# A change to a kernel

A Trainium2 kernel in raw Bass. Each change is traced through the code before it is run; then its result is given, and at the end why.

## The inputs

From the reference program:

~~~python
D_MODEL = 1024
BATCH = 1
SEQ = 256
DEPTH = 2
CHUNK = 64
N_A_LAYERS = DEPTH // 2
N_B_LAYERS = DEPTH - N_A_LAYERS
HEAD_DIM = 64
MIX_WIDTH = D_MODEL
MEM_HEADS = 4
MEM_WIDTH = MEM_HEADS * HEAD_DIM
MIXER_WIDTH = MIX_WIDTH - MEM_WIDTH
POOL_WINDOWS = (2, 4, 8, 16)
POOL_GROUPS = len(POOL_WINDOWS)
POOL_GROUP_WIDTH = MIXER_WIDTH // POOL_GROUPS
ATTN_HEADS = MIXER_WIDTH // HEAD_DIM
KV_HEADS = 4
GQA_GROUP = ATTN_HEADS // KV_HEADS
WINDOW = 128
WINDOW_CHUNKS = WINDOW // CHUNK
ROT_DIM = HEAD_DIM // 4
ROPE_THETA = 500000.0
D_FF = ((8 * D_MODEL // 3 + 127) // 128) * 128
N_MEM = 256
EPS = 1e-6
NEG_INF = -1e30
kernel_name = 'hybrid_pool_swa_sink_yoco_encoder'
_drawn_inputs = setup_inputs
def setup_inputs(seed: int = 0) -> dict:
    key = jax.random.key(seed)
    ks = jax.random.split(key, 26)
    def nrm(k, shape, fan_in):
        return jax.random.normal(k, shape, jnp.float32) * (fan_in ** -0.5)
    def gain(k, shape):
        return 1.0 + 0.05 * jax.random.normal(k, shape, jnp.float32)
    start = jax.random.randint(ks[2], (BATCH, 1), 0, 4096, dtype=jnp.int32) * CHUNK
    positions = (start + jnp.arange(SEQ, dtype=jnp.int32)[None, :]).astype(jnp.int32)
    return {
        'x': jax.random.normal(ks[0], (BATCH, SEQ, D_MODEL), jnp.float32),
        'mem': jax.random.normal(ks[1], (BATCH, N_MEM, D_MODEL), jnp.float32),
        'positions': positions,
        'ffn1_norm': gain(ks[3], (DEPTH, D_MODEL)),
        'ffn1_w_gate_up': nrm(ks[4], (DEPTH, D_MODEL, 2 * D_FF), D_MODEL),
        'ffn1_w_down': nrm(ks[5], (DEPTH, D_FF, D_MODEL), D_FF),
        'mix_norm': gain(ks[6], (DEPTH, D_MODEL)),
        'w_in': nrm(ks[7], (DEPTH, D_MODEL, MIX_WIDTH), D_MODEL),
        'w_out': nrm(ks[8], (DEPTH, MIX_WIDTH, D_MODEL), MIX_WIDTH),
        'pool_w': nrm(ks[9], (N_A_LAYERS, POOL_GROUPS, POOL_GROUP_WIDTH, POOL_GROUP_WIDTH), POOL_GROUP_WIDTH),
        'pool_scale': gain(ks[10], (N_A_LAYERS, MIXER_WIDTH)),
        'attn_q_norm': gain(ks[11], (N_B_LAYERS, HEAD_DIM)),
        'attn_sinks': 0.5 * jax.random.normal(ks[12], (N_B_LAYERS, ATTN_HEADS), jnp.float32),
        'kv_norm': gain(ks[13], (D_MODEL,)),
        'w_kv': nrm(ks[14], (D_MODEL, 2 * KV_HEADS * HEAD_DIM), D_MODEL),
        'k_norm': gain(ks[15], (HEAD_DIM,)),
        'mem_norm': gain(ks[16], (DEPTH, D_MODEL)),
        'w_mem_kv': nrm(ks[17], (DEPTH, D_MODEL, 2 * MEM_WIDTH), D_MODEL),
        'mem_q_norm': gain(ks[18], (DEPTH, HEAD_DIM)),
        'mem_k_norm': gain(ks[19], (DEPTH, HEAD_DIM)),
        'ffn2_norm': gain(ks[20], (DEPTH, D_MODEL)),
        'ffn2_w_gate_up': nrm(ks[21], (DEPTH, D_MODEL, 2 * D_FF), D_MODEL),
        'ffn2_w_down': nrm(ks[22], (DEPTH, D_FF, D_MODEL), D_FF),
    }
def setup_inputs(seed=0):
    import zlib
    import numpy as np
    out = dict(_drawn_inputs(seed))
    spreads = {}
    factors = {'attn_q_norm': 8.0,
     'attn_sinks': 8.0,
     'kv_norm': 7.912,
     'k_norm': 8.0,
     'mem_norm': 8.0,
     'mem_q_norm': 8.0,
     'mem_k_norm': 8.0}
    for name, (base, spread) in spreads.items():
        noise = np.random.default_rng([zlib.crc32(name.encode()), seed]).standard_normal(out[name].shape)
        drawn = base * np.exp(spread * noise) if base else spread * noise
        out[name] = __import__('jax').numpy.asarray(drawn.astype(out[name].dtype))
    for name, factor in factors.items():
        out[name] = (out[name] * factor).astype(out[name].dtype)
    return out
~~~

## The kernel

This version passes the check below. Parts that the changes do not touch are left out, as marked.

~~~python
from contextlib import ExitStack
import numpy as np
import concourse.bass as bass
from concourse import mybir
F32 = mybir.dt.float32
F32R = mybir.dt.float32r
I32 = mybir.dt.int32
ALU = mybir.AluOpType
ACT = mybir.ActivationFunctionType
AX = mybir.AxisListType
P = 128
D = 1024
S = 256
NT = S // P
KC = D // P
FF = ((8 * D // 3 + 127) // 128) * 128
FB = 256
STEPS = FF // FB
HD = 64
MIXER = 768
# ... lines 21 to 29 left out
ROT = HD // 4
RH = ROT // 2
EPS = 1e-6
# ... lines 33 to 39 stand in the diff
TR_BANK = 6
KV_BANK = GU_BANK + 2
def two_pi_parts():
# ... lines 43 to 81 left out
GAINS = 9
FIRST_GAINS = 2
WEIGHT_GAIN = {"mkv0": 2, "mkv1": 3}
# ... lines 85 to 91 stand in the diff
HEADNORMS = ["mk0", "mq0", "k1", "mk1", "qa1", "qm1"]
HEADSUMS = ["mk0", "mq0", "k1", ("qa1", 0), ("qa1", 1), "mk1", ("qm1", 0), ("qm1", 1)]
HEADREADY = ["k1", "mk1"]
HEADTS = [("mq0", 7, 1), ("mk1", 1, 3)]
# ... lines 96 to 98 left out
          ("band", 0, 0, 8, P), ("band", 1, 0, 8, P), ("band", 0, 8, 4, P), ("mem", 0, 0, MEMH, 2 * P),
          ("band", 1, 8, 4, P), ("mem", 1, 0, MEMH, 2 * P)]
LAYER_ROUNDS = [(0, 2), (2, 8)]
ACT_COPIED = (2, 5, 6, 7)
Z_ORDER = [(0, 1), (0, 0), (1, 0), (1, 1)]
ROUND_BANK = (6, 4, 4, 6, 4, 6, 4, 6)
TURN_BANK = {("H0", 0, 1): 0, ("H0", 1, 1): 2,
          ("Y1", 0, 0): 0, ("Y1", 0, 1): 3, ("Y1", 1, 0): 2, ("Y1", 1, 1): 7}
SMALL_LOADS = 31
BLOCK = 32
BLOCKS = P // BLOCK
EARLY = max(WINDOWS)
POOL_CHUNKS = MIXER // P
POOL_BANKS = ((4, 4), (5, 3), (1, 1), (0, 2))
# ... lines 113 to 116 left out
POOL_OUT_BANK = (SUM_BANK + 2, SUM_BANK, SUM_BANK + 3, GU_BANK + 1, SUM_BANK + 1, GU_BANK + 3)
SOFT = 1024
def shape_constants():
    ident = np.eye(P, dtype=np.float32)
# ... lines 121 to 132 left out
    return {
        "c_ident": ident,
# ... lines 135 to 139 left out
def encoder_kernel(nc, a, out):
    with ExitStack() as ctx:
        def sb(name, shape, dt=F32):
            return ctx.enter_context(nc.sbuf_tensor(name, shape, dt))
        def sem(name):
            return ctx.enter_context(nc.semaphore(name))
        ps = ctx.enter_context(nc.psum_tensor("ps", [P, 8, 512], F32))
# ... lines 147 to 157 left out
        both = sb("mainT", [P, KC, 2, S], F32R)
        tr_hi = {n: sb(f"{n}T_hi", [P, KC, S], F32R) for n in ("side", "y")}
        tr_lo = {n: sb(f"{n}T_lo", [P, KC, S], F32R) for n in ("side", "y")}
# ... lines 161 to 185 left out
        gain_rows = [pT[0:FIRST_GAINS * KC, 0, 0:P], pT[0:(GAINS - FIRST_GAINS) * KC, 0, P:2 * P]]
# ... lines 187 to 191 left out
        ident = sb("ident", [P, P])
# ... lines 193 to 214 left out
        warm = probs[:, 0, 0:256].bitcast(mybir.dt.bfloat16)
        gain_col = sb("gain_col", [P, FIRST_GAINS * KC + 2 * BLOCK])
        table_scratch = gain_col[:, FIRST_GAINS * KC + 2 * BLOCK - 1:]
        x_landed = [sem(f"x_landed{t}") for t in range(NT)]
# ... lines 219 to 229 left out
        first_landed = [sem(f"first_landed{k}") for k in range(KC)]
        first_x_landed = [sem(f"first_x_landed{t}") for t in range(NT)]
        second_x_landed = sem("second_x_landed")
# ... lines 233 to 238 stand in the diff
        hi_ready = [sem(f"hi_ready{s}") for s in range(SLOTS)]
        lo_ready = [sem(f"lo_ready{s}") for s in range(SLOTS)]
        weights_used = [sem(f"weights_used{s}") for s in range(SLOTS)]
        row_summed = sem("row_summed")
        row_scaled = sem("row_scaled")
        turned = [[sem(f"turned{t}{b}") for b in range(2)] for t in range(NT)]
        scaled = [[sem(f"scaled{t}{b}") for b in range(2)] for t in range(NT)]
        split_hi = [[sem(f"split_hi{t}{b}") for b in range(2)] for t in range(NT)]
        split_lo = [[sem(f"split_lo{t}{b}") for b in range(2)] for t in range(NT)]
# ... lines 248 to 260 left out
        h_ready = [[sem(f"h_ready{t}{b}") for b in range(2)] for t in range(NT)]
# ... lines 262 to 266 left out
        warm_ready = sem("warm_ready")
# ... lines 268 to 310 left out
        def sum_of(eng, r, t, b):
# ... lines 312 to 317 left out
            elif t == 0:
# ... lines 319 to 321 left out
        def half(w, b):
            return w[:, 2 * b:2 * b + 2, :]
        def split_no(name):
# ... lines 325 to 335 stand in the diff
            g = SPLIT_GAIN["H0"] * KC + k
            return gain_col[:, g:g + 1]
        def scaled_view(t, b):
            return z[:, t, b * 512:(b + 1) * 512].rearrange("p (k t) -> p k t", k=4)
        def row_scale(name, t):
            c = SUMS.index(name) * NT + t
            return row_rs[:, c:c + 1]
        def row_scaled_no(name, t):
            return SUMS.index(name) * NT + t + 1
# ... lines 345 to 349 left out
        def query_no(n, t):
            return QUERIES.index((n, t)) + 1
        def head_no(name):
            return HEADSUMS.index(name) + 1
        def turn_bank(name, t, b):
            return TURN_BANK.get((name, t, b), SUM_BANK + 2 * t + b)
        def turned_view(name, t, b):
            if name == "M":
                return mem_turned[b][:, :, t * P:(t + 1) * P]
            return ps[:, turn_bank(name, t, b), :].rearrange("p (k t) -> p k t", k=4)
# ... lines 360 to 362 left out
        def score_view(r):
            kind, t, h0, nh, width = ROUNDS[r]
            bank = ROUND_BANK[r]
            return ps[:, bank:bank + 2, 0:nh // 2 * width].rearrange("p w (q k) -> p w q k", k=width)
        def scale_view(r):
            kind, t, h0, nh, width = ROUNDS[r]
            if r < LAYER_ROUNDS[0][1]:
                return head_rs[:, HEADNORMS.index("mq0"), t * MEMH:(t + 1) * MEMH]
            if h0 == 0 and kind == "band":
                return head_rs[:, HEADNORMS.index("qa1"), 8 * t:8 * t + 8]
            first = 8 * t + (4 if kind == "mem" else 0)
            return head_rs[:, HEADNORMS.index("qm1"), first:first + 4]
# ... lines 375 to 396 left out
        def z_bank(l, t, n):
            return (SUM_BANK + t + 2 * (1 - n)) if l == 0 else (GU_BANK if n == 0 else SUM_BANK + 2) + t
# ... lines 399 to 401 left out
        def _(sp):
# ... lines 403 to 441 left out
            def load_first(k):
                sp.dma_start(w_raw[FIRST_UNIT[k // 4][0]][:, k % 4, :].rearrange("p (j f) -> p j f", j=2),
                             w_gu["ffn0"][:, k, :, 0:FB]).then_inc(first_landed[k], 16)
            def load_x(t, b):
                sp.dma_start(h[:, t, b * 512:(b + 1) * 512],
                             x_dram[:, t, b * 512:(b + 1) * 512]).then_inc(x_landed[t], 16)
            for t in range(NT):
                sp.dma_start(h[:, t, 0:256], x_dram[:, t, 0:256]).then_inc(first_x_landed[t], 16)
            load_first(0)
            load_first(1)
# ... lines 452 to 459 stand in the diff
                sp.wait_ge(memory_keys_turned, 1)
                for i in range(BLOCKS):
                    for j in range(BLOCKS // 2):
# ... lines 463 to 484 left out
            for t, b in ((0, 0), (0, 1), (1, 0)):
                sp.wait_ge(h_ready[t][b], 6)
                sp.dma_start(out_dram[:, t, b * 512:(b + 1) * 512],
                             h[:, t, b * 512:(b + 1) * 512]).then_inc(out_landed, 16)
            for e in range(2):
                sp.wait_ge(h_ready[1][1], 6 + e)
                cols = slice(512 + e * 256, 512 + (e + 1) * 256)
                sp.dma_start(out_dram[:, 1, cols], h[:, 1, cols]).then_inc(out_landed, 16)
            sp.wait_ge(out_landed, 16 * (2 * NT + 1))
        @block.gpsimd
        def _(pool):
# ... lines 496 to 500 left out
            def row_roots(name):
                for t in range(NT):
                    c = SUMS.index(name) * NT + t
# ... lines 504 to 507 left out
            def head_roots(entry):
                name, t = (entry, None) if isinstance(entry, str) else entry
                x = HEADNORMS.index(name)
                cols = slice(0, 8) if t is None else slice(8 * t, 8 * t + 8)
                pool.wait_ge(head_summed, head_no(entry))
                share, eps = (1.0, EPS * HD) if "q" in name else (1.0 / HD, EPS)
# ... lines 514 to 520 stand in the diff
            nc.gpsimd.memset(head_gain_col[0:ROT, 4:5], 1.0).then_inc(ones_ready, 1)
            pool.wait_ge(ones_ready, 3)
            nc.gpsimd.memset(head_gain_col[HD:HD + ROT, 2:3], 1.0).then_inc(ones_ready, 1)
            nc.gpsimd.memset(head_gain_col[HD:HD + ROT, 4:5], 1.0).then_inc(ones_ready, 1)
# ... lines 525 to 556 left out
            for name, first, n in GAIN_ROWS[1:]:
                src = a[name].rearrange("l (k p) -> (l k) p", p=P) if n == 2 else a[name].rearrange("(k p) -> k p", p=P)
                row = (first - FIRST_GAINS) * KC
                pool.dma_start(gain_rows[1][row:row + n * KC, :], src).then_inc(gains_landed[1], 16)
            row_roots("H0")
            assert len(small) == SMALL_LOADS
            mem_tokens = a["mem"][0].rearrange("(i f) c -> f i c", f=BLOCK)
            for e in range((SMALL_LOADS + 3) // 4):
# ... lines 565 to 567 left out
                if e < KC // 2:
                    for k in (2 * e, 2 * e + 1):
                        for q in range(BLOCKS):
                            cols = slice(k * P + q * BLOCK, k * P + (q + 1) * BLOCK)
                            pool.dma_start(mem_blocks[q * BLOCK:(q + 1) * BLOCK, k, :].rearrange("f (i c) -> f i c", c=BLOCK),
                                           mem_tokens[:, :, cols]).then_inc(mem_blocks_landed, 16)
            row_roots("M")
            row_roots("H2")
# ... lines 576 to 587 left out
            row_roots("H3")
            row_roots("H45")
            head_roots("k1")
            pool.wait_ge(head_ready, HEADREADY.index("k1") + 1)
# ... lines 592 to 599 left out
            row_roots("H7")
# ... lines 601 to 605 left out
            row_roots("H8")
        @block.scalar
        def _(act):
            def high(stage, unit, j, halves=(0, 1), turn=0):
                s, c = unit
                landings = 32 if s == UNIT["ffn0", 1][0] else 0
                for b in halves:
# ... lines 613 to 617 left out
                    else:
                        for kk in (2 * b, 2 * b + 1):
                            g = WEIGHT_GAIN[stage] * KC + 4 * j + kk
                            ins = nc.scalar.activation(w_hi[s][:, kk, :], w_raw[s][:, kk, :], ACT.Copy,
                                                       scale=gain_col[:, g:g + 1])
                    ins.then_inc(hi_ready[s], 1)
            def high_first(k):
                s, _ = FIRST_UNIT[k // 4]
                act.wait_ge(first_landed[k], 16)
                nc.scalar.copy(w_hi[s][:, k % 4, :], w_raw[s][:, k % 4, :]).then_inc(hi_ready[s] if k % 2 else first_hi, 1)
# ... lines 628 to 637 left out
            def row_sum(name, t):
                src = ycat if name == "M" else h
                c = SUMS.index(name) * NT + t
                if name == "M":
                    act.wait_ge(mem_landed, 16)
                elif name == "H0":
                    act.wait_ge(first_x_landed[t], 16)
                    act.wait_ge(second_x_landed, 16)
                    act.wait_ge(x_landed[t], 16)
                else:
                    act.wait_ge(h_ready[t][0], STEP_OF[name])
                    act.wait_ge(h_ready[t][1], STEP_OF[name])
                if c > 0:
                    act.wait_ge(row_summed, c)
                nc.scalar.activation(squares, src[:, t, :], ACT.Square,
# ... lines 653 to 659 stand in the diff
                    src = turned_view(name, t, b)
                elif name == "Y1":
                    act.wait_ge(o_done, 2 * (LAYER_ROUNDS[1][0] + (t if b == 0 else 3 + 2 * t) + 1))
                    src = turned_view(name, t, b)
                else:
                    act.wait_ge(turned[t][b], turn_no(name))
                    src = turned_view(name, t, b)
                nc.scalar.copy(tr_hi[SPLIT_INTO.get(name, "main")][:, 4 * b:4 * b + 4, t * P:(t + 1) * P],
                               src).then_inc(split_hi[t][b], 1)
            def parts(f, c, fb):
                if fb == 0:
                    act.wait_ge(gu_done, f * STEPS + c + 1)
                elif isinstance(c, int) and (f, c) == (0, 0):
# ... lines 673 to 678 left out
                nc.scalar.copy(gate_up_f[:, :, fb, :],
                               ps[:, GU_BANK + 2 * fb:GU_BANK + 2 * fb + 2, S:2 * S]).then_inc(parts_copied, 1)
# ... lines 681 to 690 left out
            def gained(k, t):
                return nc.scalar.activation(tr_hi["main"][:, k, t * P:(t + 1) * P], first_turned_view(k, t), ACT.Copy,
                                            scale=first_gain(k))
            def split_first(k, t):
                act.wait_ge(first_turned[t], 1)
                gained(k, t).then_inc(first_x_hi, 1)
            def split_second(t):
# ... lines 698 to 703 stand in the diff
                e0 = f * STEPS
                def first_step():
                    if f == 0:
# ... lines 707 to 759 left out
                if FOLLOWING[name] is not None:
                    high_unit(FOLLOWING[name], 1)
                    into = "K45" if after == "H45" else after
# ... lines 763 to 768 left out
            def head_copy(y):
                name, bank, g = HEADTS[y]
# ... lines 771 to 775 left out
                nc.scalar.activation(dst[:, :, :].rearrange("p n t -> p (n t)"), src, ACT.Copy,
                                     scale=head_gain_col[:, g:g + 1]).then_inc(headT_ready, 1)
            def memory_key_copy():
                for landed in memory_keys_landed:
                    act.wait_ge(landed, 16 * BLOCKS * BLOCKS // 2)
                nc.scalar.activation(mkT[:, :, :].rearrange("p n (t c) -> p t n c", t=NT),
                                     memory_rows.rearrange("p (t n) c -> p t n c", t=NT), ACT.Copy,
                                     scale=head_gain_col[:, 0:1]).then_inc(headT_ready, 1)
            def key_copy():
                act.wait_ge(keys_landed, 16 * KVH * BLOCKS * BLOCKS)
                nc.scalar.activation(kT[:, :, :], key_rows, ACT.Copy, scale=head_gain_col[:, 2:3]).then_inc(headT_ready, 1)
            def query_copy(n, t):
                i = QUERIES.index((n, t))
# ... lines 789 to 791 left out
                if n == 0:
                    ins = nc.scalar.activation(dst, src, ACT.Copy, scale=head_gain_col[:, 4:5])
                else:
                    nc.scalar.activation(dst[:, 0:2, :], src[:, 0:2, :], ACT.Copy, scale=head_gain_col[:, 4:5])
                    ins = nc.scalar.activation(dst[:, 2:4, :], src[:, 2:4, :], ACT.Copy, scale=head_gain_col[:, 5:6])
                ins.then_inc(qT_ready, 1)
            def z_copy(l, n, t):
                norm = "H2" if l == 0 else "H7"
                done = Z_ORDER.index((l, n)) + 1
# ... lines 801 to 803 left out
                scale, src, cols = row_scale(norm, t), ps[:, z_bank(l, t, n), :], slice(n * 512, (n + 1) * 512)
                if l == 0 and n == 0:
                    ins = nc.scalar.activation(zp_hi[:, t, cols], src, ACT.Copy, scale=scale)
                elif l == 0:
                    nc.scalar.activation(z[:, t, MIXER:D], src[:, MIXER - 512:512], ACT.Copy, scale=scale)
                    ins = nc.scalar.activation(zp_hi[:, t, 512:MIXER], src[:, 0:MIXER - 512], ACT.Copy, scale=scale)
                else:
                    ins = nc.scalar.activation(z[:, t, cols], src, ACT.Copy, scale=scale)
                ins.then_inc(z_ready, 1)
            def query_squares(n, t):
                i = QUERIES.index((n, t))
# ... lines 815 to 819 left out
            def memory_high(t):
                act.wait_ge(o_done, 2 * (t + 1))
                nc.scalar.copy(tr_hi["y"][:, POOL_CHUNKS:KC, t * P:(t + 1) * P], memory_out(t)).then_inc(y_hi_ready, 1)
            def pool_high(i):
                k = POOL_OUT[i]
                act.wait_ge(pool_y_done, POOL_OUT_DONE[i])
                nc.scalar.activation(tr_hi["y"][:, k, :], pool_out(k), ACT.Copy,
                                     scale=pool_scale[:, k:k + 1]).then_inc(y_hi_ready, 1)
            def table_of(function):
                nc.scalar.activation(table_scratch[:, :], table_scratch[:, :], function)
            def exponentials(r):
# ... lines 831 to 836 left out
                for n, w, q, head in slots(r):
                    ins = nc.scalar.activation(probs_view(r)[:, n, :], score_view(r)[:, w, q, :], ACT.Exp,
                                               bias=neg_max[:, r % 2, n:n + 1], scale=scale_view(r)[:, head:head + 1],
# ... lines 840 to 842 left out
            act.dma_start(ident[:, :], a["c_ident"]).then_inc(ident_landed, 16)
# ... lines 844 to 847 left out
            nc.scalar.copy(gain_col[:, 0:FIRST_GAINS * KC], ps[:, TR_BANK, 0:FIRST_GAINS * KC]).then_inc(gains_ready, 1)
            act.wait_ge(gains_ready, 1)
            for k in range(2):
                split_first(k, 0)
                split_first(k, 1)
                high_first(k)
# ... lines 854 to 863 stand in the diff
            row_sum("H0", 1)
            def sines():
                act.wait_ge(angle_ready, 1)
                nc.scalar.activation(rope[:, 6, :, :], rope[:, 4, :, :], ACT.Sin)
# ... lines 868 to 877 left out
            def attention_split_out(name, after):
                high_unit(name, 0, (0,))
                split("Y1", 1, 1)
# ... lines 881 to 890 left out
            ffn(0, "H0", "H2")
# ... lines 892 to 905 left out
            for i, (left, right) in enumerate(POOL_BANKS):
# ... lines 907 to 909 left out
                if left == right:
                    for c, rows in enumerate((slice(0, HD), slice(HD, P))):
                        nc.scalar.copy(pooledT[left][rows, :],
                                       ps[rows, SUM_BANK + i, c * S:(c + 1) * S]).then_inc(pooled_ready, 1)
                else:
                    place = POOL_PLACES.index(left)
                    nc.scalar.copy(pooled_first[:, place:place + 2, :],
                                   ps[:, SUM_BANK + i, :].rearrange("p (k t) -> p k t", k=2)).then_inc(pooled_ready, 1)
# ... lines 918 to 925 left out
            pool_split_out("ffn1", "H3")
            ffn(1, "H3", "H45", sines)
            high_unit("ffn2", 0)
            split("H45", 0, 0)
            split("H45", 1, 0)
            high_unit("ffn2", 1)
            split("H45", 0, 1)
            for t in range(NT):
                product_done(act, t, kv_done, 1, UNIT["kv", 1])
                act.wait_ge(row_scaled, row_scaled_no("H45", t))
                nc.scalar.activation(kv_sb[:, t, :], ps[:, KV_BANK + t, :], ACT.Copy,
                                     scale=row_scale("H45", t)).then_inc(kv_ready, 1)
# ... lines 938 to 971 left out
            split("Y1", 0, 1)
# ... lines 973 to 977 left out
            attention_split_out("ffn3", "H8")
            ffn(3, "H8", None)
        @block.vector
        def _(dve):
# ... lines 982 to 986 left out
            def low(stage, unit, j, halves=(0, 1), turn=0):
                s, c = unit
                for b in halves:
# ... lines 990 to 993 left out
                    else:
                        for kk in (2 * b, 2 * b + 1):
                            g = WEIGHT_GAIN[stage] * KC + 4 * j + kk
# ... lines 997 to 1010 left out
            def scale(name, t, b):
                g = SPLIT_GAIN[name] * KC + 4 * b
                dve.wait_ge(turned[t][b], turn_no(name))
                if name == "H45":
                    dve.wait_ge(split_lo[t][b], split_no("K45"))
                    dve.wait_ge(split_hi[t][b], split_no("K45"))
                nc.vector.tensor_tensor(scaled_view(t, b), turned_view(name, t, b),
                                        gain_col[:, g:g + 4].unsqueeze(2).to_broadcast([P, 4, P]),
                                        ALU.mult).then_inc(scaled[t][b], 1)
            def split(name, t, b):
                dest = SPLIT_INTO.get(name, "main")
                hi = tr_hi[dest][:, 4 * b:4 * b + 4, t * P:(t + 1) * P]
                lo = tr_lo[dest][:, 4 * b:4 * b + 4, t * P:(t + 1) * P]
                dve.wait_ge(split_hi[t][b], split_no(name))
                nc.vector.tensor_tensor(lo, scaled_view(t, b) if name in SCALES else turned_view(name, t, b),
                                        hi.bitcast(F32), ALU.subtract).then_inc(split_lo[t][b], 1)
            def gained(k, t):
                return nc.vector.scalar_tensor_tensor(
                    out=tr_lo["main"][:, k, t * P:(t + 1) * P], in0=first_turned_view(k, t), scalar=first_gain(k),
                    in1=tr_hi["main"][:, k, t * P:(t + 1) * P].bitcast(F32), op0=ALU.mult, op1=ALU.subtract)
            def split_first(k, t):
                dve.wait_ge(first_x_hi, first_quarter_no(k, t))
                gained(k, t).then_inc(first_x_lo, 1)
            def split_second(t):
# ... lines 1035 to 1040 stand in the diff
            def mem_turns():
                dve.wait_ge(mem_blocks_landed, 16 * KC * BLOCKS)
                for b in range(2):
# ... lines 1044 to 1048 left out
            def scale_rows(norm):
                first = SUMS.index(norm) * NT
# ... lines 1051 to 1060 left out
            def gain_columns():
                dve.wait_ge(gains_landed[1], 16 * (len(GAIN_ROWS) - 1))
                for r in range(2):
                    for i in range(BLOCKS):
                        c = FIRST_GAINS * KC + r * BLOCK
# ... lines 1066 to 1068 left out
            def adds(f, c, fb):
                bank = GU_BANK + 2 * fb
                n = (f * STEPS + c) * 2 + (fb + 1)
                dve.wait_ge(parts_copied, n)
                nc.vector.tensor_tensor(silu_g[:, fb, :], ps[:, bank, 0:S], silu_g[:, fb, :],
                                        ALU.add).then_inc(gate_summed, 1)
                nc.vector.tensor_tensor(act_f[:, fb, :], ps[:, bank + 1, 0:S], act_f[:, fb, :],
# ... lines 1076 to 1095 left out
            def residual(r, norm, t, b):
# ... lines 1097 to 1102 left out
                nc.vector.scalar_tensor_tensor(out=part, in0=ps[:, SUM_BANK + 2 * t + b, :], scalar=weight, in1=part,
                                               op0=ALU.mult, op1=ALU.add).then_inc(h_ready[t][b], 1)
            def ffn(f, norm, after, behind=None):
                name = f"ffn{f}"
                gate = UNIT[name, "gate"]
                r = SUM_STAGES.index(name)
# ... lines 1109 to 1168 left out
                if after is None:
# ... lines 1170 to 1176 left out
                    for e in range(2):
                        dve.wait_ge(last_done, e + 1)
                        part = h[:, 1, 512 + e * 256:512 + (e + 1) * 256]
                        nc.vector.scalar_tensor_tensor(out=part, in0=ps[:, GU_BANK + e, 0:256],
                                                       scalar=row_scale(norm, 1), in1=part,
                                                       op0=ALU.mult, op1=ALU.add).then_inc(h_ready[1][1], 1)
# ... lines 1183 to 1203 left out
            def head_sums(name):
# ... lines 1205 to 1209 left out
                nc.vector.tensor_reduce(head_ss[:, HEADNORMS.index(name), 0:n], sq, AX.X, ALU.add).then_inc(head_summed, 1)
# ... lines 1211 to 1315 left out
            def pool_split_out(name, after):
                r = SUM_STAGES.index("out0")
# ... lines 1318 to 1320 left out
                scale(after, 0, 0)
# ... lines 1322 to 1324 left out
                scale(after, 1, 0)
                residual(r, None, 0, 1)
                split(after, 1, 0)
                scale(after, 0, 1)
# ... lines 1329 to 1332 left out
            def attention_split_out(name, after):
                r = SUM_STAGES.index("out1")
                residual(r, None, 0, 0)
                low_unit(name, 0, (0,))
                split("Y1", 1, 1)
                low_unit(name, 0, (1,))
                residual(r, None, 0, 1)
                scale(after, 0, 0)
# ... lines 1341 to 1343 left out
                scale(after, 0, 1)
                residual(r, None, 1, 1)
                low_unit(name, 1, (0,))
# ... lines 1347 to 1352 stand in the diff
                split_first(k, 1)
                low_first(k)
# ... lines 1355 to 1366 stand in the diff
            ffn(0, "H0", "H2", gain_columns)
            def pooled_share():
                i = POOL_BANKS.index((SWAPPED, SWAPPED))
                dve.wait_ge(pooled_done, i + 1)
                nc.vector.tensor_copy(pooledT[SWAPPED][HD:P, :], ps[0:HD, SUM_BANK + i, 0:S])
                link(nc.vector.tensor_copy(pooledT[SWAPPED][0:HD, :], ps[HD:P, SUM_BANK + i, S:2 * S]))
# ... lines 1373 to 1378 left out
            def memory_low(t):
                cols = slice(t * P, (t + 1) * P)
                dve.wait_ge(y_hi_ready, t + 1)
                nc.vector.tensor_tensor(tr_lo["y"][:, POOL_CHUNKS:KC, cols], memory_out(t),
                                        tr_hi["y"][:, POOL_CHUNKS:KC, cols].bitcast(F32),
# ... lines 1384 to 1390 left out
            def pool_low(n, t):
                cols = slice(0, 512) if n == 0 else slice(512, MIXER)
                dve.wait_ge(row_scaled, row_scaled_no("H2", t))
                dve.wait_ge(z_ready, Z_ORDER.index((0, n)) * NT + t + 1)
                nc.vector.scalar_tensor_tensor(out=zp_lo[:, t, cols], in0=ps[:, z_bank(0, t, n), 0:cols.stop - cols.start],
                                               scalar=row_scale("H2", t), in1=zp_hi[:, t, cols].bitcast(F32),
                                               op0=ALU.mult, op1=ALU.subtract).then_inc(pool_lo_ready, 1)
            low_unit("z0b", 0)
            mkv0 = (mkv_sb, mkv_done, mkv_ready, 0, "mkv0", "M", GU_BANK)
# ... lines 1400 to 1430 left out
            pool_split_out("ffn1", "H3")
            ffn(1, "H3", "H45", rope_tables)
            scale("H45", 0, 0)
            scale("H45", 1, 0)
# ... lines 1435 to 1453 left out
            ffn(2, "H45", "H7", keys)
# ... lines 1455 to 1461 left out
            mkv1 = (mkv_sb, mkv_done, mkv_ready, NT, "mkv1", "M", SUM_BANK)
# ... lines 1463 to 1478 left out
            split("Y1", 0, 0)
# ... lines 1480 to 1484 left out
            split("Y1", 1, 0)
# ... lines 1486 to 1490 left out
            split("Y1", 0, 1)
# ... lines 1492 to 1496 left out
            attention_split_out("ffn3", "H8")
            ffn(3, "H8", None)
        @block.tensor
        def _(pe):
            def turn(name, src, t, b):
                for k in range(4):
                    c = (4 * b + k) * P
                    mm = pe.transpose(ps[:, turn_bank(name, t, b), k * P:(k + 1) * P], src[:, t, c:c + P], ident[:, :])
                mm.then_inc(turned[t][b], 1)
            def turn_first(t, part):
                pe.wait_ge(first_x_landed[t] if part == 0 else second_x_landed, 16)
                if part == 1:
                    pe.wait_ge(first_x_lo, first_quarter_no(1, NT - 1))
                for kk in range(2):
                    k = 2 * part + kk
                    mm = pe.transpose(first_turned_view(k, t), h[:, t, k * P:(k + 1) * P], ident[:, :])
                mm.then_inc(first_turned[t] if part == 0 else turned[t][0], 1)
            def turn_h(name, t, b):
                if name == "H0":
                    pe.wait_ge(x_landed[t], 16)
                else:
                    pe.wait_ge(h_ready[t][b], STEP_OF[name])
                turn(name, h, t, b)
            def gate_sums(fb, j):
                return ps[:, GU_BANK + 2 * fb + j, :].rearrange("p (c t) -> p c t", c=2)
            def long_product(units, k, fb, j, tokens=slice(0, S), start=False, stop=False):
                cols = slice(j * FB + fb * P, j * FB + (fb + 1) * P)
                return pe.matmul(gate_sums(fb, j)[:, :, tokens], w_hi[units[k // 4][0]][:, k % 4, cols],
                                 both[:, k, :, tokens], start=start, stop=stop)
            def short_product(units, k, fb, j, tokens=slice(0, S)):
                cols = slice(j * FB + fb * P, j * FB + (fb + 1) * P)
                return pe.matmul(gate_sums(fb, j)[:, 0, tokens], w_lo[units[k // 4][0]][:, k % 4, cols],
# ... lines 1529 to 1542 left out
            def first_high(k, blocks):
                s, _ = FIRST_UNIT[k // 4]
                if blocks[0] == 0:
# ... lines 1546 to 1552 stand in the diff
                    else:
                        pe.wait_ge(first_hi, k // 2 + 1)
                for fb in blocks:
                    for j in range(2):
                        cols = slice(j * FB + fb * P, j * FB + (fb + 1) * P)
                        pe.matmul(ps[:, GU_BANK + 2 * fb + j, :], w_hi[s][:, k % 4, cols],
                                  both[:, k, :, :].rearrange("p c t -> p (c t)"), start=k == 0, stop=False)
            def first_low(k, blocks):
                s, _ = FIRST_UNIT[k // 4]
                if blocks[0] == 0:
                    if k % 2:
                        pe.wait_ge(lo_ready[s], k % 4 // 2 + 1)
                    else:
                        pe.wait_ge(first_lo, k // 2 + 1)
                for fb in blocks:
                    for j in range(2):
                        cols = slice(j * FB + fb * P, j * FB + (fb + 1) * P)
                        mm = pe.matmul(ps[:, GU_BANK + 2 * fb + j, 0:S], w_lo[s][:, k % 4, cols], both[:, k, 0, :],
                                       start=False, stop=k == KC - 1)
                if blocks[-1] == 1 and k % 2 == 1:
                    mm.then_inc(weights_used[s], 1)
                if blocks == (0,) and k == KC - 1:
                    mm.then_inc(gu_done, 1)
            def first_piece(k, blocks):
                first_high(k, blocks)
                first_low(k, blocks)
            def first_step():
                first_piece(0, (0, 1))
                turn_first(0, 1)
# ... lines 1582 to 1593 stand in the diff
            def three(dst, x_hi, x_lo, wh, wl, start, stop):
                pe.matmul(dst, x_hi, wh, start=start, stop=False)
                pe.matmul(dst, x_hi, wl, start=False, stop=False)
                return pe.matmul(dst, x_lo, wh, start=False, stop=stop)
            def product(units, turn, t, dst, src, split_name, wait_src, hook=None, chunks=range(KC), first=0):
                for k in chunks:
# ... lines 1600 to 1603 left out
                    if wait_src and kk == 0:
                        pe.wait_ge(split_lo[t][k // 4], split_no(split_name))
                    if t == 0 and kk % 2 == 0:
                        pe.wait_ge(lo_ready[s], (c + turn) * 2 + (kk // 2 + 1))
                    mm = three(dst, tr_hi[src][:, k, t * P:(t + 1) * P], tr_lo[src][:, k, t * P:(t + 1) * P],
                               w_hi[s][:, kk, :], w_lo[s][:, kk, :], k == first, k == KC - 1)
# ... lines 1610 to 1612 left out
            def projection(name, src, split_name, bank, done, t, hook=None):
                mm = product((UNIT[name, 0], UNIT[name, 1]), 0, t, ps[:, bank, :], src, split_name, True, hook)
                if t == 0:
                    mm.then_inc(done, 1)
            def late_tile(name):
                def hook(k):
                    if k == 3:
                        turn_h(name, 1, 0)
                        turn_h(name, 1, 1)
                return hook
            def ffn(f, norm, after, first_hook=None):
# ... lines 1624 to 1626 left out
                def gate_up_low(c, chunks=tuple(range(KC))):
                    if not isinstance(c, int) or c > 0:
                        pe.wait_ge(up_summed, (c0 + c) * 2 - 1)
                    for i, k in enumerate(chunks):
# ... lines 1631 to 1636 left out
                        elif i == 1:
# ... lines 1638 to 1640 left out
                        elif i < KC - 1:
# ... lines 1642 to 1651 left out
                def gate_up_high(c, chunks=tuple(range(KC))):
# ... lines 1653 to 1664 left out
                def first_gate_up(hook):
# ... lines 1666 to 1669 left out
                    for t in range(NT):
                        pe.wait_ge(split_lo[t][0], split_no(norm))
# ... lines 1672 to 1682 left out
                    for t in range(NT):
                        pe.wait_ge(split_lo[t][1], split_no(norm))
# ... lines 1685 to 1721 left out
                def last_halves():
                    s, _ = UNIT[name, "end"]
                    for e in range(2):
                        cols = slice(e * 256, (e + 1) * 256)
# ... lines 1726 to 1759 left out
            def turn_heads(y):
                name, bank, _ = HEADTS[y]
# ... lines 1762 to 1764 left out
                else:
                    pe.wait_ge(head_ready, HEADREADY.index(name) + 1)
# ... lines 1767 to 1865 left out
            def pooled():
                pe.wait_ge(band_ready, 3)
                reach = P + EARLY
                for i, (left, right) in enumerate(POOL_BANKS):
                    if left == right:
                        pe.wait_ge(pool_lo_ready, NT if i == 0 else 2 * NT)
                        pair = left // 3
                        dst = ps[:, SUM_BANK + i, :].rearrange("p (g t) -> p g t", g=2)
                        near, far = band0_r[pair], band1_r[:, 2 * pair:2 * pair + 2, :]
                        cols = slice(left * P, (left + 1) * P)
                        pe.matmul(dst, zp_hi[:, 0, cols], near, start=True, stop=False)
                        pe.matmul(dst[:, :, 0:reach], zp_lo[:, 0, cols], near[:, :, 0:reach], start=False, stop=False)
                        pe.matmul(dst[:, :, P:S], zp_hi[:, 1, cols], far, start=False, stop=False)
                        mm = pe.matmul(dst[:, :, P:S], zp_lo[:, 1, cols], far, start=False, stop=True)
                    else:
                        for c, k in enumerate((left, right)):
                            pe.wait_ge(pool_lo_ready, NT if k == 5 else 2 * NT)
                            g = k * P // GW
                            dst = ps[:, SUM_BANK + i, c * S:(c + 1) * S]
                            near, far = band0_r[g // 2][:, g % 2, :], band1_r[:, g, :]
                            cols = slice(k * P, (k + 1) * P)
                            pe.matmul(dst, zp_hi[:, 0, cols], near, start=True, stop=False)
                            pe.matmul(dst[:, 0:reach], zp_lo[:, 0, cols], near[:, 0:reach], start=False, stop=False)
                            pe.matmul(dst[:, P:S], zp_hi[:, 1, cols], far, start=False, stop=False)
                            mm = pe.matmul(dst[:, P:S], zp_lo[:, 1, cols], far, start=False, stop=True)
                    mm.then_inc(pooled_done, 1)
            def pool_products():
                low, high, everything = slice(0, HD), slice(HD, P), slice(0, P)
                def part(k, rows, cols, dst, start=False, stop=False):
                    return pe.matmul(dst, pool_w[rows, k, cols], pooledT[k][rows, :], start=start, stop=stop)
# ... lines 1896 to 1912 left out
            def out_part(l, t, n, j, hook=None, chunks=None):
                mm = product(column_units(f"out{l}", n), 0, t, ps[:, SUM_BANK + 2 * t + n, :], "y", f"Y{l}", l == 1, hook,
# ... lines 1915 to 1917 left out
            def turning(after, **at):
                def hook(k):
                    for where, (t, b) in at.items():
                        if k == int(where[1:]):
                            turn_h(after, t, b)
# ... lines 1923 to 1933 left out
            def end_tile(name):
                def hook(k):
                    if k == 3:
# ... lines 1937 to 1951 stand in the diff
            projection("mkv0", "side", "M", GU_BANK, mkv_done, 0, late_tile("H2"))
            projection("mkv0", "side", "M", GU_BANK + 1, mkv_done, 1)
            z0b = ("z0b", "main", "H2")
# ... lines 1955 to 1965 left out
            z0a = ("z0a", "main", "H2")
# ... lines 1967 to 1974 left out
            def first_chunks(k):
# ... lines 1976 to 1978 left out
                pe.wait_ge(y_lo_ready, NT + POOL_OUT.index(k) + 1)
# ... lines 1980 to 1984 left out
            pool_out_ends("H3")
            ffn(1, "H3", "H45", end_tile("H3"))
            projection("kv", "y", "K45", KV_BANK, kv_done, 0, late_tile("H45"))
            projection("kv", "y", "K45", KV_BANK + 1, kv_done, 1)
            ffn(2, "H45", "H7")
            def first_queries(k):
# ... lines 1991 to 1993 left out
                elif k == 6:
# ... lines 1995 to 2001 left out
            def second_turns(k):
                if k == 0:
                    turn_probs(2)
                elif k == 4:
                    turn_probs(3)
                    turn_heads(1)
                elif k == 6:
                    pe.wait_ge(headT_ready, 4)
                    turn_query(1, 0)
            z1a, z1b = ("z1a", "main", "H7"), ("z1b", "main", "H7")
            mkv1 = ("mkv1", "side", "M")
            projection(*z1a, z_bank(1, 0, 0), z_done, 0, late_tile("H7"))
            projection(*z1a, z_bank(1, 1, 0), z_done, 1)
            projection(*mkv1, SUM_BANK, mkv_done, 0, first_queries)
            projection(*mkv1, SUM_BANK + 1, mkv_done, 1, first_scores)
# ... lines 2017 to 2049 left out
            pe.wait_ge(split_lo[0][1], split_no("Y1"))
            out_part(1, 1, 1, 0)
            attention_out_ends("H8", end_00, end_01)
            ffn(3, "H8", None, end_tile("H8"))
# ... lines 2054 to 2071 left out
~~~

## The check

Each version is built for the chip and then run in the instruction-level simulator with its race detector on. The run must end, and the outputs must be finite and agree with the reference within bounds. A version can fail by a data race, a semaphore race, a deadlock, NaN or inf, wrong values, a read of memory that it has not written, or a refusal by the build. The simulator fills memory that was never written with NaN and refuses most reads of bytes that still belong to an earlier tile.

## Change 1, to the kernel above

~~~diff
--- before.py
+++ after.py
@@ -33,7 +33,7 @@
 NEG_INF = -1e30
 SM_SCALE = HD ** -0.5
 SLOTS = 3
-WARM_PRODUCTS = (6, 4)
+WARM_PRODUCTS = (5, 3)
 MAGIC = 1.5 * 2.0 ** 23
 SUM_BANK = 0
 GU_BANK = 4
@@ -85,7 +85,7 @@
 SPLIT_GAIN = {"H0": 0, "H45": 1, "H2": 4, "H7": 5, "H3": 6, "H8": 7, "K45": 8}
 SUMS = ["H0", "M", "H2", "H3", "H45", "H7", "H8"]
 TURNS = ["H0", "H2", "H3", "H45", "H7", "H8"]
-SCALES = ["H0", "H2", "H3", "K45", "H45", "H7", "H8"]
+SCALES = ["H2", "H3", "K45", "H45", "H7", "H8"]
 SPLITS = ["H0", "M", "H2", "H3", "K45", "H45", "H7", "Y1", "H8"]
 SPLIT_INTO = {"M": "side", "Y1": "y", "K45": "y"}
 STEP_OF = {"H0": 0, "H2": 1, "H3": 2, "H45": 3, "H7": 4, "H8": 5}
@@ -233,6 +233,8 @@
         first_turned = [sem(f"first_turned{t}") for t in range(NT)]
         first_x_hi = sem("first_x_hi")
         first_x_lo = sem("first_x_lo")
+        late_x_hi = sem("late_x_hi")
+        late_x_lo = sem("late_x_lo")
         first_hi = sem("first_hi")
         first_lo = sem("first_lo")
         raw_landed = [[sem(f"raw_landed{s}{b}") for b in range(2)] for s in range(SLOTS)]
@@ -325,11 +327,11 @@
             return SPLITS.index(name) + 1
         def turn_no(name):
             return TURNS.index("H45" if name == "K45" else name) + 1
-        def scale_no(name, t, b):
-            return SCALES.index(name) + 1 - (b == 0)
+        def scale_no(name):
+            return SCALES.index(name) + 1
         def first_turned_view(k, t):
-            bank = 2 * t + (k if k < 2 else 1)
-            return ps[:, SUM_BANK + bank, k * P:(k + 1) * P]
+            bank = 2 * t + (k if k < 2 else 1) if k < 4 else turn_bank("H0", t, 1)
+            return ps[:, SUM_BANK + bank, k % 4 * P:(k % 4 + 1) * P]
         def first_quarter_no(k, t):
             return NT * k + t + 1
         def first_gain(k):
@@ -452,8 +454,8 @@
             sp.dma_start(h[:, :, 256:512], x_dram[:, :, 256:512]).then_inc(second_x_landed, 16)
             load_x(0, 1)
             load_first(2)
+            load_first(3)
             load_x(1, 1)
-            load_first(3)
             for k in range(4, KC):
                 load_first(k)
             def memory_keys():
@@ -514,7 +516,6 @@
                 link(nc.gpsimd.tensor_scalar(head_ms[:, x, cols], head_ss[:, x, cols], share, eps, ALU.mult, ALU.add))
                 nc.gpsimd.tensor_tensor(head_rs[:, x, cols], head_ms[:, x, cols], minus_half[:, 0:8],
                                         ALU.pow).then_inc(head_scaled, 1)
-            nc.gpsimd.memset(warm[:, :], 0.0).then_inc(warm_ready, 1)
             link(nc.gpsimd.memset(minus_half[:, :], -0.5))
             nc.gpsimd.memset(table_scratch[:, :], 0.0).then_inc(ones_ready, 1)
             nc.gpsimd.memset(head_gain_col[0:ROT, 2:3], 1.0).then_inc(ones_ready, 1)
@@ -653,7 +654,7 @@
                                      accum_out=row_ss[:, c:c + 1]).then_inc(row_summed, 1)
             def split(name, t, b):
                 if name in SCALES:
-                    act.wait_ge(scaled[t][b], scale_no(name, t, b))
+                    act.wait_ge(scaled[t][b], scale_no(name))
                     src = scaled_view(t, b)
                 elif name == "M":
                     act.wait_ge(mem_blocks_turned, b + 1)
@@ -698,6 +699,13 @@
                 act.wait_ge(turned[t][0], turn_no("H0"))
                 gained(2, t)
                 gained(3, t).then_inc(split_hi[t][0], 1)
+            def split_third(t):
+                act.wait_ge(turned[t][1], turn_no("H0"))
+                gained(4, t)
+                gained(5, t).then_inc(late_x_hi, 1)
+            def split_fourth(t):
+                gained(6, t)
+                gained(7, t).then_inc(split_hi[t][1], 1)
             def ffn(f, norm, after, behind=None):
                 name = f"ffn{f}"
                 gate = UNIT[name, "gate"]
@@ -854,10 +862,13 @@
             split_second(0)
             split_second(1)
             high_first(2)
+            split_third(0)
+            split_fourth(0)
             high_first(3)
-            split("H0", 0, 1)
-            split("H0", 1, 1)
-            for k in range(4, KC):
+            split_third(1)
+            high_first(4)
+            split_fourth(1)
+            for k in range(5, KC):
                 high_first(k)
             row_sum("H0", 0)
             high("ffn0", UNIT["ffn0", 1], 1, (0,), turn=1)
@@ -1035,6 +1046,14 @@
                 dve.wait_ge(split_hi[t][0], split_no("H0"))
                 gained(2, t)
                 gained(3, t).then_inc(split_lo[t][0], 1)
+            def split_third(t):
+                dve.wait_ge(late_x_hi, t + 1)
+                gained(4, t)
+                gained(5, t).then_inc(late_x_lo, 1)
+            def split_fourth(t):
+                dve.wait_ge(split_hi[t][1], split_no("H0"))
+                gained(6, t)
+                gained(7, t).then_inc(split_lo[t][1], 1)
             def scaled_split(name, t, b):
                 scale(name, t, b)
                 split(name, t, b)
@@ -1347,6 +1366,7 @@
                 split(after, 0, 1)
                 scaled_split(after, 1, 1)
                 low_unit(name, 1, (1,))
+            nc.vector.memset(warm[:, :], 0.0).then_inc(warm_ready, 1)
             dve.wait_ge(gains_ready, 1)
             for k in range(2):
                 split_first(k, 0)
@@ -1355,12 +1375,12 @@
             split_second(0)
             split_second(1)
             low_first(2)
-            scale("H0", 0, 1)
-            scale("H0", 1, 1)
+            split_third(0)
+            split_fourth(0)
             low_first(3)
-            split("H0", 0, 1)
-            split("H0", 1, 1)
+            split_third(1)
             low_first(4)
+            split_fourth(1)
             low_first(5)
             low_first(6)
             low_first(7)
@@ -1546,7 +1566,9 @@
                     for t in range(NT):
                         if k < 2:
                             pe.wait_ge(first_x_lo, first_quarter_no(k, t))
-                        elif k in (2, 4):
+                        elif k == 4:
+                            pe.wait_ge(late_x_lo, t + 1)
+                        elif k in (2, 6):
                             pe.wait_ge(split_lo[t][k // 4], split_no("H0"))
                     if k % 2:
                         pe.wait_ge(hi_ready[s], k % 4 // 2 + 1)
@@ -1582,12 +1604,11 @@
                 turn_first(1, 1)
                 first_piece(1, (0, 1))
                 turn_h("H0", 0, 1)
-                turn_h("H0", 1, 1)
                 first_piece(2, (0, 1))
                 first_high(3, (0, 1))
-                first_high(4, (0, 1))
+                turn_h("H0", 1, 1)
                 first_low(3, (0, 1))
-                first_low(4, (0, 1))
+                first_piece(4, (0, 1))
                 for fb in range(2):
                     for k in range(5, KC):
                         first_piece(k, (fb,))
@@ -1937,15 +1958,16 @@
                         turn_h(name, 1, 1)
                 return hook
             pe.wait_ge(warm_ready, 1)
-            def keep_warm(n):
+            def keep_warm(n, cols=512):
                 for _ in range(n):
-                    pe.matmul(ps[:, GU_BANK, :], warm[:, 0:P], warm[:, :], start=True, stop=True)
+                    pe.matmul(ps[:, GU_BANK, 0:cols], warm[:, 0:P], warm[:, 0:cols], start=True, stop=True)
             keep_warm(WARM_PRODUCTS[0])
+            keep_warm(1, 256)
             pe.wait_ge(ident_landed, 16)
+            turn_first(0, 0)
             pe.wait_ge(gains_landed[0], 16)
             pe.transpose(ps[:, TR_BANK, 0:FIRST_GAINS * KC], gain_rows[0],
                          ident[0:FIRST_GAINS * KC, 0:FIRST_GAINS * KC]).then_inc(gains_turned, 1)
-            turn_first(0, 0)
             turn_first(1, 0)
             keep_warm(WARM_PRODUCTS[1])
             ffn(0, "H0", "H2")
~~~

### Trace

1. Hunks in order.
 - `WARM_PRODUCTS` becomes (5, 3).
 - "H0" leaves `SCALES`.
 - `late_x_hi` and `late_x_lo` are added.
 - `scale_no` loses its `b` term, and `first_turned_view` covers k = 4..7.
 - `load_first(3)` moves ahead of `load_x(1, 1)`.
 - The Pool memset of `warm` goes; a DVE memset replaces it.
 - ACT and DVE each gain `split_third` and `split_fourth`, which replace `scale`/`split` of H0 at b = 1.
 - The PE waits for k = 4 and 6 change, `turn_h("H0", 1, 1)` and piece 4 are reordered, and `keep_warm` gets a width.
 - `turn_first(0, 0)` moves ahead of the gains transpose.

2. Does the semaphore numbering still fit? Formerly for b = 0, H2 waited `SCALES.index + 1 - 1` = 1; now the index is 0, so 1 again. For b = 1, H0 no longer increments `scaled[t][1]`, so H2's increment is the first, and the number is again 1. `split_hi[t][1]` gets one increment, from `gained(7, t).then_inc(split_hi[t][1], 1)`, and `split_no("H0")` is 1. `split_lo[t][1]` likewise. Counts agree.

3. The views: k = 4..7 gives bank `turn_bank("H0", t, 1)`, that is 0 for t = 0 and 2 for t = 1, with columns `k % 4 * P`. `turn` writes block k of the same bank at the same columns. The gain column is `SPLIT_GAIN["H0"] * KC + k`, 4 to 7, inside the 16 first columns that ACT fills before `gains_ready`. Operands are the shape of those used for k = 0..3: one PSUM input and SBUF for the rest, legal on DVE.

4. Can `turn_h("H0", 0, 1)` overwrite bank 0 while k = 0 is still read there? PE has passed `pe.wait_ge(first_x_lo, first_quarter_no(1, NT - 1))`, value 4, inside `turn_first(0, 1)`. DVE increments after `gained`, which itself followed ACT's. All four first-quarter reads are over, for bank 2 as well.

5. Warm-up: DVE writes all of `warm` and increments `warm_ready`; PE waits 1 before the first product. The 256-column product reads a subset of `warm` and writes bank 4, columns 0:256. The later k = 0 product in bank 4 has `start=k == 0`. The early `turn_first(0, 0)` follows `pe.wait_ge(ident_landed, 16)` and waits `first_x_landed[0]` itself; it writes banks 0 and 1, while the gains transpose uses bank 6. ACT reading bank 6 next meets PE writes in banks 2, 3 and 4 only.

6. Deadlock? PE order: `turn_h` t=0, piece 2, high 3, `turn_h` t=1, low 3, piece 4. ACT: high 2, third(0), fourth(0), high 3, third(1), high 4, fourth(1). PE's high 3 needs ACT's high 3, which needs only `turned[0][1]`, already issued. ACT's third(1) needs `turned[1][1]`, which follows high 3. DVE: low 2, third(0), fourth(0), low 3, third(1), low 4, fourth(1). PE's piece 4 needs `late_x_lo` 2, from DVE third(1), and `first_hi` 3, from high 4; neither waits for piece 4. Landings of `load_first(3)` and `load_x(1, 1)` have separate semaphores, so the swap of loads closes no cycle.

7. Data into PE: k = 4 waits `late_x_lo` for 1 and then 2. That covers k = 5 too, since `gained(5, t)` carries the increment. k = 6 waits `split_lo[t][1]`, which covers 7. With blocks (0,) the waits run at fb = 0, and fb = 1 comes later on PE. No unwritten operand is reached.

8. PSUM access by ACT and DVE together. For t = 0, ACT runs `gained(4, 0)`, then `gained(5, 0).then_inc(late_x_hi, 1)`, then at once `gained(6, 0)` and `gained(7, 0)`, all reading bank 0 on 128 partitions. `split_fourth` on ACT has no wait. DVE's `dve.wait_ge(late_x_hi, t + 1)` passes at 1, after which `gained(4, 0)` reads bank 0 columns 0:128. Is anything ordering it against ACT's reads of columns 256:512? ACT waits on nothing from DVE there, and DVE does not wait for `split_hi[0][1]` until its own `split_fourth`. DVE's third(0) and ACT's fourth(0) are therefore unordered in one bank and all four quadrants.

9. Is a pair of reads harmless? The Trainium skill's PSUM page says that ScalarE-read with VectorE-read on one bank and quadrant raises `PSUM_COLLISION`, even at disjoint columns, and that colliding readers mostly get wrong data. So disjoint columns do not close the question.

10. Did the old H0 path avoid this? For k < 2, `bank = 2 * t + (k if k < 2 else 1)` puts k = 0 in bank 0 and k = 1 in bank 1. ACT reading k = 1 thus never shares a bank with DVE reading k = 0. `split_second` increments only after both reads of its bank, and ACT then moves to bank 3. The removed `scale("H0", 0, 1)` read bank 0 on DVE alone, and ACT read the copy in `z`. The new code signals halfway through a bank that ACT goes on reading.

11. For t = 1 the same pair lies in bank 2: `high_first(4)` stands between ACT's third(1) and fourth(1), which moves timing but gives no order. DVE's third(1) can still run beside ACT's fourth(1). Later, PE's next use of banks 0 and 2 follows `split_lo[t][1]`, so no write joins in.

12. Everything but step 8 closes: counts, waits, addresses and operand legality. The expected first failure is the unordered ACT and DVE reads of PSUM bank 0 in `split_fourth(0)` on ACT and `split_third(0)` on DVE, a bank conflict. The overlap is likely in time as well, because ACT continues directly after its increment. The doubt left is whether the race detector counts two reads; were it to ignore them, the values would be right and the version would pass.

Verdict before the run: it fails with a data race (chance of passing: 35 in 100).

### Result

The version failed with a data race.

~~~text
PsumBankConflict: PSUM bank conflict (core 0): DVE READ(ps) and the earlier Activation READ(ps) both use PSUM bank 0, partitions 0-31, and nothing orders them: the earlier instruction is Activation instruction #19 and engine DVE is only synchronized with Activation instructions through #17.
Prior Instruction I-1017 : ACT Activation out=[dt.float32r@mainT_set+3584:[[4096, 128], [1, 128]]] in=[dt.float32@ps_set+384:[[4096, 128], [1, 128]], 0, dt.float32@gain_col_set+7:[[80, 128], [1, 1]], 0] func=ActivationFunctionType.Copy  update:S[split_hi01]++1
Current Instruction I-2168 : DVE TensorScalarPtr wait:S[late_x_hi]>=1 out=[dt.float32r@mainT_set+2304:[[4096, 128], [1, 128]]] in=[dt.float32@ps_set:[[4096, 128], [1, 128]], dt.float32@gain_col_set+4:[[80, 128], [1, 1]], dt.float32@mainT_set+2048:[[4096, 128], [1, 128]]] op0=AluOpType.mult reverse0=False op1=AluOpType.subtract reverse1=False apply_transpose=False is_tensor_scalar_addr=False is_scalar_tensor_tensor=True is_tensor_tensor_scan=False negate_second_output=False 
~~~

## Trying a fix

Step 8: DVE I-2168 is `gained(4, 0)`, synchronized through Activation #17, `gained(5, 0)`; I-1017, #19, is `gained(7, 0)`. Bank 0 needs an order, as does bank 2. Making ACT's `split_fourth` wait for `late_x_lo` serves both and keeps the half-bank signal.

~~~diff
--- before.py
+++ after.py
@@ -705,4 +705,5 @@
                 gained(5, t).then_inc(late_x_hi, 1)
             def split_fourth(t):
+                act.wait_ge(late_x_lo, t + 1)
                 gained(6, t)
                 gained(7, t).then_inc(split_hi[t][1], 1)
~~~

ACT reads k = 6 and 7 only after DVE has read k = 4 and 5, and DVE's `split_fourth` already waits for `split_hi[t][1]`, so the readers alternate in both banks. The new wait needs DVE's `low_first(2)` or `low_first(3)`, whose ACT work comes earlier, so no cycle appears. Both increments of `late_x_lo` come in order from DVE. The remaining risk is a fault in the moved warm-up memset or the left-out lines that the first stop hid. Chance of passing: 87 in 100.

The patched version passed the check.

The passing run confirms that the conflict is gone and that the added wait closes no cycle; the patched version was not run on a chip. The body of DVE's `low_first` is left out, so the try's claim that its ACT work comes earlier rests on lines not printed. The patch cures the fault. It gives up the overlap of ACT's `split_fourth` with DVE's `split_third` on the same tile, for both tiles, and `high_first(3)` now queues behind that wait. DVE's `split_third` could wait for `split_hi[t][1]` instead, at the cost of the half-bank signal (not run).

## Why change 1 failed

The rule is the message's: two engines that read one PSUM bank in the same 32-partition quadrant need an order. The Trainium skill's PSUM page agrees. Before the change, only DVE's `scale` read these banks for H0 at b = 1, and `scaled[t][1]` then sent ACT to the copy in `z`. On a chip the results would be harmed if the reads overlap in time (not run).

The trace in hindsight. Step 8 decided it, and step 9 rightly refused disjoint columns as an excuse. One slip, step 6: high 3 "needs only `turned[0][1]`". `high_first` also has `act.wait_ge(first_landed[k], 16)`, so it needs the load of k = 3 too; no cycle follows, because the SP queue issues that load without any printed wait in front of it. Step 12's doubt whether two reads count is settled: the message reports READ against READ. The t = 1 pair of step 11 is not in the message, but the code leaves it just as unordered; the patched version orders it by the same line, with `late_x_lo` at 2.

To carry over. When a semaphore is moved to signal part of a PSUM bank, check whether the signalling engine goes on touching that bank in the same 32-partition quadrant while the woken engine uses it. On this checker and by the PSUM page, two such reads by ScalarE and VectorE conflict when nothing orders them, even at disjoint columns.
